# A change to a kernel

A Trainium2 kernel in raw Bass. Each change is traced through the code before it is run; then its result is given, and at the end why.

## The inputs

From the reference program:

~~~python
D_MODEL = 1024
BATCH = 1
SEQ = 1024
DEPTH = 1
DEC_BATCH = 8
DEC_SEQ = 16
PAST_LEN = 512
CHUNK = 64
Q_BLOCK = 128
EPS = 1e-6
ROPE_BASE = 10000.0
MLA_HEADS = 8
MLA_NOPE = 64
MLA_ROPE = 32
MLA_V = 64
MLA_Q_LORA = 256
MLA_KV_LORA = 128
MLA_SCALE = (MLA_NOPE + MLA_ROPE) ** -0.5
RET_HEADS = 4
RET_DK = 64
RET_DV = 64
RET_SCALE = RET_DK ** -0.5
SB_HEADS = 4
SB_HD = 64
SB_SCALE = SB_HD ** -0.5
MEM_TOKENS = 256
MEM_HEADS = 4
MEM_HD = 128
MEM_SCALE = MEM_HD ** -0.5
D_FF = 2816
CONV_W = 3
MLA_WIDTH = MLA_HEADS * MLA_V
RET_WIDTH = RET_HEADS * RET_DV
SB_WIDTH = SB_HEADS * SB_HD
MIX_WIDTH = MLA_WIDTH + RET_WIDTH + SB_WIDTH
IN_SIZES = (MLA_Q_LORA, MLA_KV_LORA, MLA_ROPE, RET_HEADS * RET_DK, RET_HEADS * RET_DK, RET_WIDTH, RET_WIDTH, SB_WIDTH, SB_WIDTH, SB_WIDTH)
IN_WIDTH = sum(IN_SIZES)
IN_SPLIT_POINTS = tuple(int(c) for c in np.cumsum(IN_SIZES)[:-1])
kernel_name = 'hybrid_mla_retention_stickbreak_streaming_step'
~~~

The reference program's inputs, by name, type and shape:

~~~text
x_prompt: float32 [1, 1024, 1024]
x_sample: float32 [8, 16, 1024]
cache_mla_ckv: float32 [1, 8, 512, 128]
cache_mla_kpe: float32 [1, 8, 512, 32]
state_ret: float32 [1, 8, 4, 64, 64]
cache_sb_k: float32 [1, 8, 512, 4, 64]
cache_sb_v: float32 [1, 8, 512, 4, 64]
cache_mem_k: float32 [1, 8, 256, 4, 128]
cache_mem_v: float32 [1, 8, 256, 4, 128]
state_ffn_conv: float32 [1, 8, 2, 5632]
mem_prompt: float32 [1, 256, 1024]
g_mix: float32 [1, 1024]
w_in: float32 [1, 1024, 2208]
g_q_lora: float32 [1, 256]
w_q_up: float32 [1, 256, 768]
g_kv_lora: float32 [1, 128]
w_kv_up: float32 [1, 128, 1024]
g_ret_norm: float32 [1, 256]
w_out: float32 [1, 1024, 1024]
g_mem_q: float32 [1, 1024]
g_mem_kv: float32 [1, 1024]
w_mem_q: float32 [1, 1024, 512]
w_mem_k: float32 [1, 1024, 512]
w_mem_v: float32 [1, 1024, 512]
w_mem_o: float32 [1, 512, 1024]
g_ffn: float32 [1, 1024]
w_ffn_up: float32 [1, 1024, 5632]
w_ffn_conv: float32 [1, 3, 5632]
b_ffn_conv: float32 [1, 5632]
w_ffn_down: float32 [1, 2816, 1024]
g_final: float32 [1024]
~~~

## The kernel

This version passes the check below. Parts that the changes do not touch are left out, as marked.

~~~python
from contextlib import ExitStack
import numpy as np
import concourse.bass as bass
from concourse import mybir
F32 = mybir.dt.float32
F32R = mybir.dt.float32r
ALU = mybir.AluOpType
ACT = mybir.ActivationFunctionType
AX = mybir.AxisListType
P = 128
D = 1024
KB = D // P
TP = 1024
DB, DS = 8, 16
TS = DB * DS
T = TP + TS
CH = 384
NCH = T // CH
PAST = 512
MEM = 256
DFF = 2816
NFF = DFF // P
# ... lines 23 to 28 left out
HD = 64
# ... lines 30 to 32 left out
NTILE = TP // P
# ... lines 34 to 39 left out
def passed(block):
    return IN_ORDER.index(block) + 1
W_MEM = 0
W_IN = W_MEM + 8
W_OUT = W_IN + NZ
W_MQ = W_OUT + KB
W_MO = W_MQ + GH
W_FFN = W_MO + 4
NGRP = NFF // 2
NW = W_FFN + 6 * NGRP
G_IN = 0
G_OUT = G_IN + NZ * NCH
G_MQ = G_OUT + KB * NCH
G_MO = G_MQ + GH * NCH
G_UP = G_MO + KB * NCH
UP_BEFORE = 2 * (NZ + KB + GH) + 5 * 4
EXT = 2 + TP + DB * (2 + DS)
CONSTS = (("g_mix", KB), ("g_mem_q", KB), ("g_mem_kv", KB), ("g_ffn", KB), ("g_final", KB),
          ("g_q", 2), ("g_kv", 1), ("g_ret", 2), ("decay128", 2), ("decay16", 2),
          ("b_conv", 2 * NFF), ("w_conv", 6 * NFF))
CONST_AT = {}
NCONST = 0
for _name, _n in CONSTS:
    CONST_AT[_name] = NCONST
    NCONST += _n
S_WIDTHS = (512, 512, 128)
# ... lines 66 to 72 stand in the diff
N_SB = len(STEPS)
FIRST, END, SB_S_STEP = [], [], []
for _i in range(NP):
    FIRST.append(len(STEPS))
    for _j in range(NTILE):
        STEPS.append(("mla", _i, _j))
        if (_i, _j) in SB_S_AFTER:
            SB_S_STEP.append(len(STEPS))
            STEPS.append(("sbs", SB_S_AFTER[_i, _j], PAST // P))
    END.append(len(STEPS))
# ... lines 83 to 87 left out
for _t, (_kind, _, _) in enumerate(STEPS):
    ITEM.append([])
    PREVIOUS.append([])
    RANK.append([])
    for _hh in range(n_heads(_t)):
        _of = "max" if _kind == "mla" else "masked"
        ITEM[-1].append(_n)
        PREVIOUS[-1].append(_last[_hh])
        RANK[-1].append(_count[_of])
# ... lines 97 to 125 left out
def build(nc, io):
    ctx = ExitStack()
    with ctx:
        def sem(name):
            return ctx.enter_context(nc.semaphore(name))
        base = (nc.sbuf_base + 63) // 64 * 64
        top = nc.sbuf_top
        ctx.enter_context(nc.sbuf_tensor("slab", [P, (top - base - 64) // 4], F32))
        class Region:
            def __init__(self, at, size):
                self.at, self.end = at, at + size
            def __call__(self, name, shape, dt=F32):
                size = 4 * int(np.prod(shape[1:]))
                t = nc.alloc_sbuf_tensor_at(name, list(shape), dt, offset=self.at)
                self.at += (size + 31) // 32 * 32
                assert self.at <= self.end, (name, self.at - self.end)
                return t
        ROW = 4 * T
        off_w = base
        off_s = off_w + 24576
        off_a = off_s + 31552
# ... lines 147 to 150 left out
        w_raw = r("w_raw", [P, 2, KB, P])
# ... lines 152 to 156 left out
        ones = r("ones", [P, P])
        bd = r("bd", [P, P])
        eps = r("eps", [P, 1])
# ... lines 160 to 165 left out
        rstd = r("rstd", [P, T])
        at_square = r.at
        square = r("square", [P, T])
        sumsq = r("sumsq", [P, T])
        assert off_a - r.at >= 0
        r = Region(off_a, off_b - off_a)
        act_hi = r("act_hi", [P, KB, T], F32R)
        act_lo = r("act_lo", [P, KB, T], F32R)
# ... lines 174 to 234 left out
        r = Region(off_b + Z_CQ * ROW, 2 * ROW)
        lat_pe += [r(f"lat_pe{n}", [P, PAST])[:] for n in range(2)]
        w_v = r("w_v", [P, MH * VD])
        o_lat = Region(at_pair[1], 4096)("o_lat", [P, DB, MH, DS])
        r = Region(off_b, NZ * ROW)
# ... lines 240 to 242 left out
        at_x = off_b + 10 * ROW
        x = Region(at_x, KB * ROW)("x", [P, KB, T])
        qm = Region(at_x, KB * ROW)("qm", [P, GH, T])
        r = Region(off_b, 8 * ROW)
        om_hi = r("om_hi", [P, GH, T], F32R)
        om_lo = r("om_lo", [P, GH, T], F32R)
        r = Region(off_a, off_b - off_a)
        m_prob = r("m_prob", [P, 2, GH * MEM])
        m_probT = r("m_probT", [P, 4, 512])
        mk_c = r("mk_c", [P, 2, 2, GH, MEM])
        mv_c = r("mv_c", [P, 2, 2, 2, GH * P])
        qm_pair = r("qm_pair", [P, 2, 2, GH, P])
        m_max = r("m_max", [P, 2, GH])
        m_sum = r("m_sum", [P, 2, GH])
        r = Region(off_b, 10 * ROW)
        s_hi = r("s_hi", [P, 2, T], F32R)
# ... lines 259 to 264 stand in the diff
        S = [ctx.enter_context(nc.psum_tensor(f"scores{i}", [P, 1024], F32)) for i in range(2)]
        bank = [S[i // 2][:, 512 * (i % 2):512 * (i % 2) + 512] for i in range(4)]
        bank += [ctx.enter_context(nc.psum_tensor(f"bank{i}", [P, 512], F32))[:] for i in range(4, 8)]
        def const(name, k=0, n=1, rows=slice(0, P)):
            return consts[rows, CONST_AT[name] + k:CONST_AT[name] + k + n]
        consts_in, m_loaded, rope_in, ret_in = sem("consts_in"), sem("m_loaded"), sem("rope_in"), sem("ret_in")
        x_loaded = [sem(f"x_loaded{i}") for i in range(4)]
        w_loaded = [sem(f"w_loaded{i}") for i in range(2)]
        stored_mkv, stored_skv, stored_ckv = sem("stored_mkv"), sem("stored_skv"), sem("stored_ckv")
        stored_state, stored_s0 = sem("stored_state"), sem("stored_s0")
        zero_set, w_rounded, w_split, w_used = sem("zero_set"), sem("w_rounded"), sem("w_split"), sem("w_used")
        g_done, g_evac = sem("g_done"), sem("g_evac")
        sum_ready, sum_used, rstd_ready = sem("sum_ready"), sem("sum_used"), sem("rstd_ready")
        setup_done = sem("setup_done")
        m_squared, m_gained, m_rounded, m_split = sem("m_squared"), sem("m_gained"), sem("m_rounded"), sem("m_split")
        mem_evac, memT_done, memv_ready = sem("mem_evac"), sem("memT_done"), sem("memv_ready")
        x_squared, x_rounded, x_summed, x_split = sem("x_squared"), sem("x_rounded"), sem("x_summed"), sem("x_split")
        lora_squared, lora_summed, lora_normed = sem("lora_squared"), sem("lora_summed"), sem("lora_normed")
        swapped, swap_used = sem("swapped"), sem("swap_used")
        dve_own, act_own = sem("dve_own"), sem("act_own")
        tokT_done, kd_ready, tok_ready = sem("tokT_done"), sem("kd_ready"), sem("tok_ready")
        ret_scores, ret_kept, ret_q, ret_o = sem("ret_scores"), sem("ret_kept"), sem("ret_q"), sem("ret_o")
        ret_o_evac, ret_kv, ret_state = sem("ret_o_evac"), sem("ret_kv"), sem("ret_state")
        v_own_ready, s0_new = sem("v_own_ready"), sem("s0_new")
        head_squared, gated, ret_done = sem("head_squared"), sem("gated"), sem("ret_done")
        w_pass_in, attn_in, kpe_rotated, kpe_swapped, kpe_ready, kpe_spread = (
            [sem("w_pass_in0"), sem("w_pass_in1")], sem("attn_in"), sem("kpe_rotated"), sem("kpe_swapped"), sem("kpe_ready"), sem("kpe_spread"))
        stored_kpe = sem("stored_kpe")
        proj_done, q_evac, kv_evac = sem("proj_done"), sem("q_evac"), sem("kv_evac")
        s_ready, row_max, sb_masked, exp_done, p_ready = (
            sem("s_ready"), sem("row_max"), sem("sb_masked"), sem("exp_done"), sem("p_ready"))
        pt_done, pv_done, o_evac = sem("pt_done"), sem("pv_done"), sem("o_evac")
        pt_copied = {"act": sem("pt_copied_act"), "dve": sem("pt_copied_dve")}
        sample_in, lat_in = sem("sample_in"), [sem(f"lat_in{b}") for b in range(DB)]
        bands_in, cache_in = sem("bands_in"), sem("cache_in")
        new_done, new_ready, o_heads, o_sample = sem("new_done"), sem("new_ready"), sem("o_heads"), sem("o_sample")
        rows_zero, rows_ready = sem("rows_zero"), sem("rows_ready")
        mix_rounded, mix_split = sem("mix_rounded"), sem("mix_split")
        xb_in, xb_out = [sem("xb_in0"), sem("xb_in1")], [sem("xb_out0"), sem("xb_out1")]
        ms_ready, m_row_max, m_exp, m_norm, mt_done, mt_copied, m_pv, om_rounded, om_split = (
            sem(n) for n in ("ms_ready", "m_row_max", "m_exp", "m_norm", "mt_done", "mt_copied", "m_pv",
# ... lines 306 to 317 stand in the diff
            return consts[:, bass.ds(blk + CONST_AT["b_conv"], 1)]
        def chunk_done(eng, slot, before, c):
            if c < NCH - 1:
                eng.wait_ge(g_done, before + c + 1)
            else:
                eng.wait_ge(w_used, slot + 1)
        def halves(block_of_z):
            return [(block_of_z, slice(0, 64)), (block_of_z, slice(64, P))]
        def frames(c):
            return slice(CH * c, CH * c + CH)
        def tile(c):
            return slice(P * c, P * c + P)
        class Own:
            def __init__(self, eng, s):
                self.eng, self.s, self.n, self.base = eng, s, 0, 0
# ... lines 333 to 335 left out
            def settle(self):
                self.eng.wait_ge(self.s, self.base + self.n)
            def enter(self, i, per):
                self.base, self.before, self.n, self.per = self.n + per * i, self.n, 0, per
            def leave(self, rounds):
                assert self.n == self.per, self.n
                self.base, self.n = 0, self.before + rounds * self.per
        block = ctx.enter_context(nc.Block())
        @block.sync
        def _(sp):
# ... lines 346 to 349 left out
            for k in range(2):
                sp.dma_start(w_raw[:, k], io["wstream"][k]).then_inc(w_loaded[k], 16)
            for i in range(4):
                sp.dma_start(x_in[:, 2 * i:2 * i + 2], io["xT"][:, 2 * i:2 * i + 2]).then_inc(x_loaded[i], 16)
            def stream(first, last):
                with sp.Fori(first // 2, last // 2) as i:
                    for k in range(2):
                        sp.wait_ge(w_split, 2 * i + k - 1)
                        src = io["wstream"][bass.ds(2 * i + k, 1)].rearrange("a p n -> (a p) n")
                        sp.dma_start(w_raw[:, k], src).then_inc(w_loaded[k], 16)
# ... lines 360 to 364 left out
            for n, block in enumerate(IN_ORDER):
                slot = W_IN + n
# ... lines 367 to 418 left out
            def load_rotary(b):
                first = 64 * (1 - b % 2)
# ... lines 421 to 437 left out
            stream(W_OUT, W_OUT + 4)
            stream(W_OUT + 4, W_FFN)
            sp.wait_ge(w_used, W_MO)
            def load_memory(p):
                sp.dma_start(mk_c[:, p % 2], io["mk_c"][p]).then_inc(m_cache_in[p % 2], 16)
                sp.dma_start(mv_c[:, p % 2], io["mv_c"][p]).then_inc(m_cache_in[p % 2], 16)
            load_memory(0)
            load_memory(1)
            for p in range(2, DB // 2):
                sp.wait_ge(m_pv, NTILE + p - 1)
                load_memory(p)
            sp.wait_ge(m_pv, NTILE + DB // 2)
            for k in range(2):
                sp.wait_ge(xb_out[k], 16 * KB // 2)
# ... lines 452 to 465 stand in the diff
            pool.memset(zero[:], 0.0).then_inc(zero_set, 1)
            pool.wait_ge(zero_set, 1)
            def split(k, rounded):
                pool.tensor_tensor(w_hi[:, k], w_raw[:, k], zero[:].unsqueeze(2).to_broadcast([P, KB, P]),
                                   ALU.add).then_inc(w_rounded, 1)
                pool.wait_ge(w_rounded, rounded)
                pool.tensor_tensor(w_lo[:, k], w_raw[:, k], w_hi[:, k].bitcast(F32),
                                   ALU.subtract).then_inc(w_split, 1)
            for k in range(2):
                pool.wait_ge(w_loaded[k], 16)
                split(k, k + 1)
            with pool.Fori(1, NW // 2) as i:
                for k in range(2):
# ... lines 479 to 484 stand in the diff
            def roots(q, width, dst, n_frames=None):
                for n, b, at, w in sum_chunks(q) if n_frames is None else [(q, 6 + q % 2, 0, n_frames)]:
                    act.wait_ge(sum_ready, n + 1)
                    act.activation(dst[:, at:at + w], bank[b][:, 0:w], ACT.Sqrt, bias=eps[:],
                                   scale=1.0 / width).then_inc(sum_used, 1)
            act.wait_ge(m_loaded, 16)
            act.activation(m_sq[:], m_in[:], ACT.Square).then_inc(m_squared, 1)
            act.wait_ge(m_gained, 1)
            act.activation(m_hi[:], m_in[:], ACT.Copy).then_inc(m_rounded, 1)
            act.wait_ge(setup_done, 2)
            roots(Q_MEM, D, m_rstd, MEM)
            act.wait_ge(consts_in, 48)
            for kb in range(KB):
                if kb % 2 == 0:
                    act.wait_ge(x_loaded[kb // 2], 16)
                if kb >= 1:
                    act.wait_ge(x_summed, kb)
                act.activation(square[:], x_in[:, kb], ACT.Square).then_inc(x_squared, 1)
                act.activation(act_hi[:, kb], x_in[:, kb], ACT.Copy, scale=const("g_mix", kb)).then_inc(x_rounded, 1)
            roots(Q_X, D, rstd)
            for t in range(2):
                act.wait_ge(memT_done, t + 1)
                act.activation(mem_v[:, t], bank[4 + t], ACT.Copy).then_inc(memv_ready, 1)
            def swap_halves(n):
                act.wait_ge(g_evac, NCH * passed(4 + n))
                if n:
                    act.wait_ge(swap_used, n)
                for r in range(0, P, 64):
                    act.activation(swap[r:r + 32], z[r + 32:r + 64, Z_RQ + n], ACT.Copy).then_inc(swapped, 1)
                    act.activation(swap[r + 32:r + 64], z[r:r + 32, Z_RQ + n], ACT.Copy).then_inc(swapped, 1)
            act.wait_ge(x_summed, KB)
            for n in range(4):
                swap_halves(n)
            act.wait_ge(g_evac, NCH * passed(9))
            act.activation(z[:, Z_RG:Z_RG + 2], z[:, Z_RG:Z_RG + 2], ACT.Silu).then_inc(gated, 1)
            act.wait_ge(swap_used, 4)
            for n in range(2):
                act.wait_ge(g_evac, NCH * passed(n))
# ... lines 523 to 558 left out
            def sb_sigmoids(t, hh):
# ... lines 560 to 565 left out
                act.activation(prob[:, t % 2, hh, 0:width], S[hh][:, 0:width], ACT.Sigmoid,
                               scale=HD ** -0.5).then_inc(exp_done, 1)
            def sample_sigmoids(t):
# ... lines 569 to 572 left out
                act.activation(prob[:, t % 2, 0, 0:width], S[0][:, 0:width], ACT.Sigmoid,
                               scale=HD ** -0.5).then_inc(exp_done, 1)
# ... lines 575 to 590 left out
            def copy_output(t):
                kind, i, j = STEPS[t]
                act.wait_ge(pv_done, t + 1)
                if kind == "sb":
                    for hh in range(2):
                        last = act.activation(mixed[0:64, 4 + 2 * i + hh, tile(j)], bank[6][64 * hh:64 * hh + 64, 0:P],
                                              ACT.Copy)
                elif kind == "sbs":
                    out = bank[6][:, 0:256].rearrange("p (b f n) -> p b f n", b=2, f=2)
                    for h in range(SH):
                        rows = slice(64 * (h % 2), 64 * (h % 2) + 64)
                        last = act.activation(mixed[0:64, 4 + h, TP + 2 * DS * i:TP + 2 * DS * (i + 1)].rearrange(
                            "p (b t) -> p b t", b=2), out[rows, :, h // 2, DS * h:DS * h + DS], ACT.Copy)
                else:
                    act.wait_ge(stored_s0, 16)
                    last = act.activation(mixed[:, i, tile(j)], bank[6][:, 0:P], ACT.Copy)
                last.then_inc(o_evac, 1)
            def stick_breaking_queries():
                act.wait_ge(rows_zero, 1)
                for h in range(SH):
                    rows = slice(64 * (h % 2), 64 * (h % 2) + 64)
                    last = act.activation(sb_rows[rows, :, h // 2, DS * h:DS * h + DS],
                                          z[rows, Z_SQ + h // 2, TP:T].rearrange("p (b t) -> p b t", b=DB), ACT.Copy)
                last.then_inc(rows_ready, 1)
            def evacuate_chunk(i, n):
# ... lines 616 to 631 left out
                else:
                    act.wait_ge(q_evac, evacuated(i, n, "dve"))
                    for hh in range(2):
                        act.activation(q_abs[:, :, 2 * i + hh], bank[7][:, P * hh:P * hh + P].rearrange(
                            "p (b t) -> p b t", b=DB), ACT.Copy)
                        for odd, rows in enumerate((slice(64, P), slice(0, 64))):
                            last = act.activation(q_pe[rows, odd::2, 2 * i + hh], q_pass[s][64:P, hh, TP:T].rearrange(
# ... lines 639 to 662 left out
            for n in range(DB + 2):
                if n < DB:
                    act.wait_ge(row_max, 2 * NP * NTILE + n + 1)
                    act.wait_ge(pt_done, MLA_S_GROUPS[n - 2][-1] + 1 if n >= 2 else GROUPS[N_STEPS - 2 + n][0][-1] + 1)
                    act.activation(prob[:, n % 2, 0, 0:width], S[n % 2][:, 0:width], ACT.Exp,
                                   bias=neg_max[:, n % 4:n % 4 + 1],
# ... lines 669 to 703 left out
            def memory_exp(n, heads):
# ... lines 705 to 707 left out
                for h in range(heads):
                    last = act.activation(m_prob[:, n % 2, h * MEM:h * MEM + MEM], S[n % 2][:, h * MEM:h * MEM + MEM],
                                          ACT.Exp, bias=m_max[:, n % 2, h:h + 1], accum_out=m_sum[:, n % 2, h:h + 1])
                last.then_inc(m_exp, 1)
            for n in range(NTILE + DB // 2 + 1):
                if n < NTILE + DB // 2:
                    memory_exp(n, GH if n < NTILE else 1)
                    p = n - NTILE + 2
                    if 0 <= p < DB // 2:
# ... lines 717 to 720 left out
                        for bb in range(2):
                            for h in range(GH):
                                at, frame = 64 * bb + DS * h, TP + DS * (2 * p + bb)
                                last = act.activation(qm_pair[:, p % 2, bb, h, at:at + DS],
                                                      qm[:, h, frame:frame + DS], ACT.Copy)
                        last.then_inc(qm_pair_ready, 1)
                if n >= 1:
                    c = n - 1
                    for g in range(2):
# ... lines 730 to 733 left out
                        act.activation(m_probT[:, 2 * (c % 2) + g, 0:w], bank[4 + g][:, 0:w], ACT.Copy).then_inc(mt_copied, 1)
                    act.wait_ge(m_pv, c + 1)
                    at, w = (P * c, P) if c < NTILE else (TP + 2 * DS * (c - NTILE), 2 * DS)
                    act.activation(om_hi[:, :, at:at + w], bank[6 + c % 2][:, 0:GH * w].rearrange(
                        "p (h n) -> p h n", h=GH), ACT.Copy).then_inc(om_rounded, 1)
# ... lines 739 to 741 left out
            roots(Q_FFN, D, rstd)
            def first_tap(m, ab):
                act.wait_ge(g_evac, G_UP + NCH * (2 * m + ab + 1))
                act.wait_ge(conv0_in, 16)
                blk = m + NFF * ab
                saved = conv_new[:, bass.ds(blk, 1)].rearrange("p a n -> p (a n)")
                act.activation(saved[:, 0:2], ext[:, ab, TP:TP + 2], ACT.Copy)
                act.activation(saved[:, 2:].rearrange("p (b r) -> p b r", b=DB), sample_rows(ext[:, ab], DS, 2), ACT.Copy)
                act.activation(conv[:, ab, 0:EXT - 2], ext[:, ab, 0:EXT - 2], ACT.Identity, bias=conv_bias(blk),
                               scale=conv_tap(blk, 0)).then_inc(tap0_done, 1)
            def activate(m):
# ... lines 753 to 776 stand in the diff
            dve.memset(ones[:], 1.0).then_inc(setup_done, 1)
            dve.memset(eps[:], EPS).then_inc(setup_done, 1)
            dve.wait_ge(m_loaded, 16)
            dve.wait_ge(consts_in, 48)
            dve.wait_ge(m_squared, 1)
            for kb in range(KB):
                last = dve.tensor_scalar(m_in[:, kb], m_in[:, kb], const("g_mem_kv", kb), None, ALU.mult)
            last.then_inc(m_gained, 1)
            dve.wait_ge(m_rounded, 1)
            dve.wait_ge(m_gained, 1)
            dve.tensor_tensor(m_lo[:], m_in[:], m_hi[:].bitcast(F32), ALU.subtract).then_inc(m_split, 1)
            dve.wait_ge(sum_used, Q_MEM + 1)
            dve.reciprocal(m_rstd[:], m_rstd[:]).then_inc(rstd_ready, 1)
            for kb in range(KB):
                dve.wait_ge(x_squared, kb + 1)
                if kb:
                    dve.wait_ge(x_summed, kb)
                    dve.tensor_tensor(sumsq[:], sumsq[:], square[:], ALU.add).then_inc(x_summed, 1)
                else:
                    dve.tensor_copy(sumsq[:], square[:]).then_inc(x_summed, 1)
                dve.wait_ge(x_rounded, kb + 1)
                dve.scalar_tensor_tensor(act_lo[:, kb], x_in[:, kb], const("g_mix", kb), act_hi[:, kb].bitcast(F32),
                                         ALU.mult, ALU.subtract).then_inc(x_split, 1)
            dve.wait_ge(rstd_ready, 1)
            with dve.Fori(0, 4) as i:
                for k in range(2):
                    dve.wait_ge(w_used, W_MEM + 2 * i + k + 1)
                    dve.tensor_tensor(mkv[:, bass.ds(2 * i + k, 1)].rearrange("p a n -> p (a n)"),
                                      bank[4 + k][:, 0:MEM], m_rstd[:], ALU.mult).then_inc(mem_evac, 1)
            dve.wait_ge(sum_used, Q_X + 3)
            dve.reciprocal(rstd[:], rstd[:]).then_inc(rstd_ready, 1)
            dve.wait_ge(rstd_ready, 2)
            def z_evacuate(blk):
                n = passed(blk) - 1
                for c in range(NCH):
# ... lines 812 to 816 left out
                    else:
                        for half, (row, first) in enumerate(HALVES[blk]):
                            mine = slice(64 * half, 64 * half + 64)
                            last = dve.tensor_tensor(z[first:first + 64, row, frames(c)], src[mine, 0:CH],
                                                     rstd[mine, frames(c)], ALU.mult)
                        last.then_inc(g_evac, 1)
            def rotate(n):
                scale = 1.0 if n < 2 else HD ** -0.5
# ... lines 825 to 895 left out
            for p in range(2):
                for half in range(2):
                    dve.wait_ge(ret_kv, NTILE + 2 * p + half + 1)
                    for _, rows in halves(p):
                        at = rows.start
                        src = bank[2 * p + half].rearrange("p (b n) -> p b n", b=4)[rows, :, at:at + HD]
                        dst = s0[rows, 4 * half:4 * half + 4, p, at:at + HD]
# ... lines 903 to 1060 left out
            for n in range(NTILE + DB // 2 + 2):
# ... lines 1062 to 1075 left out
                if n >= 2:
# ... lines 1077 to 1079 left out
                    dve.tensor_tensor(om_lo[:, :, at:at + w], bank[6 + c % 2][:, 0:GH * w].rearrange(
                        "p (h n) -> p h n", h=GH), om_hi[:, :, at:at + w].bitcast(F32), ALU.subtract).then_inc(om_split, 1)
            dve.wait_ge(x_in_again, 16)
            for m in range(KB):
                for c in range(NCH):
# ... lines 1085 to 1087 left out
                    else:
                        dve.wait_ge(w_used, W_MO + m // 2 + 1)
                    dve.tensor_tensor(x[:, m, frames(c)], bank[3 * (m % 2) + c][:, 0:CH], x[:, m, frames(c)],
                                      ALU.add).then_inc(g_evac, 1)
                residual(m, 2 * KB, x[:, m], "g_ffn")
            dve.wait_ge(sum_used, Q_FFN + 3)
            dve.reciprocal(rstd[:], rstd[:]).then_inc(rstd_ready, 1)
            dve.wait_ge(rstd_ready, 4)
            dve.memset(ext[:, :, 0:2], 0.0).then_inc(ext_zero, 1)
            dve.wait_ge(ext_zero, 1)
            dve.wait_ge(conv0_in, 16)
            def up_evacuate(m, ab, slot):
                blk = m + NFF * ab
                for c in range(2):
                    chunk_done(dve, slot, UP_BEFORE + 2 * (2 * m + ab), c)
                    dve.tensor_tensor(ext[:, ab, 2 + CH * c:2 + CH * c + CH], bank[3 * ab + c][:, 0:CH],
                                      rstd[:, frames(c)], ALU.mult).then_inc(g_evac, 1)
                chunk_done(dve, slot, UP_BEFORE + 2 * (2 * m + ab), 2)
                n = TP - 2 * CH
                dve.tensor_tensor(ext[:, ab, 2 + 2 * CH:2 + TP], bank[3 * ab + 2][:, 0:n], rstd[:, 2 * CH:TP], ALU.mult)
                dve.tensor_copy(sample_rows(ext[:, ab], 0, 2),
                                conv0[:, bass.ds(blk, 1)].rearrange("p a (b r) -> p (a b) r", b=DB))
                dve.tensor_tensor(sample_rows(ext[:, ab], 2, DS), bank[3 * ab + 2][:, n:CH].rearrange(
                    "p (b t) -> p b t", b=DB), rstd[:, TP:T].rearrange("p (b t) -> p b t", b=DB),
                    ALU.mult).then_inc(g_evac, 1)
            def more_taps(m, ab):
                dve.wait_ge(tap0_done, 2 * m + ab + 1)
                c = conv[:, ab, 0:EXT - 2]
                own_v(dve.scalar_tensor_tensor(c, ext[:, ab, 1:EXT - 1], conv_tap(m + NFF * ab, 1), c, ALU.mult, ALU.add))
# ... lines 1117 to 1150 stand in the diff
                more_taps(2 * i, 0)
# ... lines 1152 to 1179 stand in the diff
                for kb in range(n_kb):
                    for n, (w, x) in enumerate(((w_hi, hi), (w_hi, lo), (w_lo, hi))):
                        mm = pe.matmul(out, w[:, k, at + kb], x(kb), start=first and kb == 0 and n == 0,
                                       stop=last and kb == n_kb - 1 and n == 2)
                return mm
            def sums(q, weights, src):
                for n, b, at, w in sum_chunks(q):
                    if n >= 2:
                        pe.wait_ge(sum_used, n - 1)
                    pe.matmul(bank[b][:, 0:w], weights[:], src[:, at:at + w], start=True,
                              stop=True).then_inc(sum_ready, 1)
            pe.wait_ge(setup_done, 2)
            pe.wait_ge(m_squared, 1)
            for kb in range(KB):
                mm = pe.matmul(bank[6][:, 0:MEM], ones[:], m_sq[:, kb], start=kb == 0, stop=kb == KB - 1)
            mm.then_inc(sum_ready, 1)
            pe.wait_ge(m_split, 1)
            def memory_pair(first):
                for k in range(2):
                    pe.wait_ge(w_split, first + k + 1)
                    split_products(bank[4 + k][:, 0:MEM], k, 0, KB, lambda kb: m_hi[:, kb],
                                   lambda kb: m_lo[:, kb]).then_inc(w_used, 1)
            memory_pair(0)
            with pe.Fori(1, 4) as i:
# ... lines 1204 to 1211 left out
            pe.wait_ge(x_summed, KB)
# ... lines 1213 to 1215 left out
            def projection(k, slot, evacuated, hi, lo):
                pe.wait_ge(w_split, slot + 1)
                for c in range(NCH):
                    if evacuated is not None:
                        pe.wait_ge(g_evac, evacuated + c + 1)
                    mm = split_products(bank[3 * k + c][:, 0:CH], k, 0, KB, lambda kb: hi[:, kb, frames(c)],
                                        lambda kb: lo[:, kb, frames(c)])
                    mm.then_inc(g_done if c < NCH - 1 else w_used, 1)
# ... lines 1224 to 1452 left out
            for n in range(n_mem + 1):
# ... lines 1454 to 1469 left out
                if n >= 1:
                    c = n - 1
                    pe.wait_ge(m_norm, c + 1)
                    blocks = 4 if c < NTILE else 1
# ... lines 1474 to 1489 left out
                    else:
                        p = c - NTILE
                        for h in range(GH):
                            for bb in range(2):
                                for k in range(2):
                                    at = 64 * bb + DS * h
                                    mm = pe.matmul(out[:, 2 * DS * h + DS * bb:2 * DS * h + DS * bb + DS],
                                                   mv_c[:, p % 2, bb, k, tile(h)],
                                                   m_probT[:, 2 * (c % 2) + k, at:at + DS], start=k == 0, stop=k == 1)
                    mm.then_inc(m_pv, 1)
            pe.wait_ge(om_split, n_mem)
            for m in range(KB):
                k = (m // 2) % 2
                if m % 2 == 0:
                    pe.wait_ge(w_split, W_MO + m // 2 + 1)
                for c in range(NCH):
                    pe.wait_ge(g_evac, G_MO + 3 * (m - 2) + c + 1)
                    mm = split_products(bank[3 * (m % 2) + c][:, 0:CH], k, 4 * (m % 2), 4,
                                        lambda kb: om_hi[:, kb, frames(c)], lambda kb: om_lo[:, kb, frames(c)])
                    mm.then_inc(w_used if m % 2 and c == NCH - 1 else g_done, 1)
            pe.wait_ge(x_summed, 3 * KB)
            sums(Q_FFN, ones, sumsq)
            def down_projection(g, first_slot):
                pe.wait_ge(s_split, 2 * g + 2)
                for m in range(KB):
                    k = m // 4
                    if m % 4 == 0:
                        pe.wait_ge(w_split, first_slot + k + 1)
                    for c in range(NCH):
                        q = NCH * m + c
                        if q >= 2:
                            pe.wait_ge(d_evac, 3 * KB * g + q - 1)
                        split_products(bank[6 + q % 2][:, 0:CH], k, 2 * (m % 4), 2, lambda kb: s_hi[:, kb, frames(c)],
                                       lambda kb: s_lo[:, kb, frames(c)]).then_inc(w_used if q % 12 == 11 else d_done, 1)
# ... lines 1524 to 1539 stand in the diff
    return np.ascontiguousarray(x.T.reshape(-1, P, x.shape[0]).transpose(1, 0, 2))
def column_blocks(w):
    k, m = w.shape
    return w.reshape(k // P, P, m // P, P).transpose(2, 1, 0, 3)
def pack_w_in(w):
    cq, ckv, kpe, rq, rk, rv, rg, sq, sk, sv = np.split(w, np.cumsum((QL, KVL, ROPE) + (RH * HD,) * 7)[:-1], axis=1)
    swapped = kpe[:, rope_swap(ROPE)]
    parts = [cq, ckv, kpe, swapped, kpe, swapped, rq, rk, rg]
    for h in range(SH):
# ... lines 1549 to 1552 left out
def positions():
    return np.concatenate([np.arange(TP), np.tile(PAST + np.arange(DS), DB)]).astype(np.float64)
def layout(a):
    io = {}
# ... lines 1557 to 1563 left out
    slots.append(column_blocks(a["w_mem_o"][0]).reshape(4, 2, P, 4, P).transpose(0, 2, 1, 3, 4))
# ... lines 1565 to 1650 left out
    io = {k: nc.dram_tensor(k, v.shape, F32, kind="ExternalInput").ap() for k, v in arrays.items()}
    for name, shape in OUTS.items():
        io[name] = nc.dram_tensor(name, shape, F32, kind="ExternalOutput").ap()
# ... lines 1654 to 1657 left out
def assemble(r):
# ... lines 1659 to 1669 left out
    conv = r["o_conv"].transpose(2, 1, 0).reshape(2 + 2 * DB, 2 * DFF)
# ... lines 1671 to 1676 left out
~~~

## The check

Each version is built for the chip and then run in the instruction-level simulator with its race detector on. The run must end, and the outputs must be finite and agree with the reference within bounds. A version can fail by a data race, a semaphore race, a deadlock, NaN or inf, wrong values, a read of memory that it has not written, or a refusal by the build. The simulator fills memory that was never written with NaN and refuses most reads of bytes that still belong to an earlier tile.

## Change 1, to the kernel above

~~~diff
--- before.py
+++ after.py
@@ -66,7 +66,7 @@
 S_AT = (0, 512, 1024)
 def sum_chunks(first):
     return [(first + n, 6 + (first + n) % 2, S_AT[n], S_WIDTHS[n]) for n in range(3)]
-Q_MEM, Q_X, Q_CQ, Q_CKV, Q_HEAD, Q_MQ, Q_FFN, Q_FINAL = 0, 1, 4, 7, 10, 22, 25, 28
+Q_MEM, Q_X, Q_CQ, Q_CKV, Q_HEAD, Q_MQ, Q_FFN = 0, 1, 4, 7, 10, 22, 25
 NP = 4
 SB_S_AFTER = {(0, 4): 0, (1, 1): 1, (1, 6): 2, (2, 3): 3}
 STEPS = [("sb", p, j) for p in range(2) for j in range(NTILE)]
@@ -259,6 +259,15 @@
         s_lo = r("s_lo", [P, 2, T], F32R)
         ext = r("ext", [P, 2, EXT])
         conv = r("conv", [P, 2, EXT])
+        r = Region(at_square, 2 * ROW)
+        last_hi = [r("last_hi0", [P, T], F32R)]
+        last_lo = [r("last_lo0", [P, T], F32R)]
+        r = Region(off_a, 8 * ROW)
+        last_hi.append(r("last_hi1", [P, T], F32R))
+        last_lo.append(r("last_lo1", [P, T], F32R))
+        y_square = r("y_square", [P, 2, CH])
+        y_sumsq = r("y_sumsq", [P, T])
+        y_rstd = r("y_rstd", [P, T])
         r = Region(at_mkv, 12288)
         conv0 = r("conv0", [P, 2 * NFF, 2 * DB])
         conv_new = r("conv_new", [P, 2 * NFF, 2 + 2 * DB])
@@ -306,12 +315,18 @@
                              "om_rounded", "om_split"))
         m_cache_in, qm_zero, qm_pair_ready, x_in_again = ([sem("m_cache_in0"), sem("m_cache_in1")], sem("qm_zero"),
                                                           sem("qm_pair_ready"), sem("x_in_again"))
-        conv0_in, ext_zero, tap0_done, conv_done, silu_done, s_product, s_rounded, s_split, d_done, d_evac, y_ready = (
+        conv0_in, ext_zero, tap0_done, conv_done, silu_done, s_product, s_rounded, s_split, d_done, d_evac = (
             sem(n) for n in ("conv0_in", "ext_zero", "tap0_done", "conv_done", "silu_done", "s_product", "s_rounded",
-                             "s_split", "d_done", "d_evac", "y_ready"))
+                             "s_split", "d_done", "d_evac"))
+        y_squared, y_gained, y_summed, y_sums, y_roots, y_scaled = (
+            sem(n) for n in ("y_squared", "y_gained", "y_summed", "y_sums", "y_roots", "y_scaled"))
+        y_ready = {"pool": sem("y_ready_pool"), "dve": sem("y_ready_dve")}
         stored_conv, stored_y = sem("stored_conv"), sem("stored_y")
         def sample_rows(t, first, n):
             return t[:, TP + 2:EXT].rearrange("p (b r) -> p b r", b=DB)[:, :, first:first + n]
+        def final_blocks(c, eng):
+            by_pool = KB if c < NCH - 1 else 3
+            return range(by_pool) if eng == "pool" else range(by_pool, KB)
         def conv_tap(blk, tap):
             return consts[:, bass.ds(3 * blk + (CONST_AT["w_conv"] + tap), 1)]
         def conv_bias(blk):
@@ -452,14 +467,23 @@
             sp.dma_start(x[:], io["x_mid"]).then_inc(x_in_again, 16)
             sp.wait_ge(stored_mkv, 16)
             sp.dma_start(conv0[:], io["conv0"]).then_inc(conv0_in, 16)
-            stream(W_FFN, NW)
+            stream(W_FFN, NW - 6)
+            for n, block in enumerate((NW - 4, NW - 3, NW - 6, NW - 5, NW - 2, NW - 1)):
+                slot = NW - 6 + n
+                sp.wait_ge(w_split, slot - 1)
+                sp.dma_start(w_raw[:, slot % 2], io["wstream"][block]).then_inc(w_loaded[slot % 2], 16)
             sp.wait_ge(tap0_done, 2 * NFF)
             sp.dma_start(io["o_conv"], conv_new[:]).then_inc(stored_conv, 16)
-            for m in range(KB):
-                sp.wait_ge(y_ready, m + 1)
-                sp.dma_start(io["o_y"][:, m], x[:, m]).then_inc(stored_y, 16)
+            for c in range(NCH):
+                for eng in ("pool", "dve"):
+                    blocks = final_blocks(c, eng)
+                    done = sum(len(final_blocks(d, eng)) for d in range(c))
+                    for first in blocks[::4]:
+                        last = min(first + 4, blocks.stop)
+                        sp.wait_ge(y_ready[eng], done + last - blocks.start)
+                        sp.dma_start(io["o_y"][:, first:last, frames(c)], x[:, first:last, frames(c)]).then_inc(stored_y, 16)
             for stored, n in ((stored_mkv, 1), (stored_skv, 8), (stored_ckv, 1), (stored_state, 1), (stored_s0, 1),
-                              (stored_kpe, 1), (stored_conv, 1), (stored_y, KB)):
+                              (stored_kpe, 1), (stored_conv, 1), (stored_y, 7)):
                 sp.wait_ge(stored, 16 * n)
         @block.gpsimd
         def _(pool):
@@ -479,6 +503,12 @@
                     pool.wait_ge(w_loaded[k], 16 * i + 16)
                     pool.wait_ge(w_used, 2 * i + k - 1)
                     split(k, 2 * i + k + 1)
+            for c in range(NCH):
+                pool.wait_ge(y_scaled, c + 1)
+                for m in final_blocks(c, "pool"):
+                    pool.wait_ge(y_gained, KB * c + m + 1)
+                    pool.tensor_tensor(x[:, m, frames(c)], x[:, m, frames(c)], y_rstd[:, frames(c)],
+                                       ALU.mult).then_inc(y_ready["pool"], 1)
         @block.scalar
         def _(act):
             own_a = Own(act, act_own)
@@ -753,24 +783,37 @@
                 act.wait_ge(conv_done, 2 * m + 1)
                 act.wait_ge(conv0_in, 16)
                 act.activation(conv[:, 0, 0:EXT - 2], conv[:, 0, 0:EXT - 2], ACT.Silu).then_inc(silu_done, 1)
-            def round_product(m, kb):
+            def round_product(m, dst):
                 act.wait_ge(s_product, m + 1)
                 act.wait_ge(conv0_in, 16)
-                act.activation(s_hi[:, kb, 0:TP], conv[:, 0, 0:TP], ACT.Copy)
-                act.activation(s_hi[:, kb, TP:T].rearrange("p (b t) -> p b t", b=DB), sample_rows(conv[:, 0], 0, DS),
+                act.activation(dst[:, 0:TP], conv[:, 0, 0:TP], ACT.Copy)
+                act.activation(dst[:, TP:T].rearrange("p (b t) -> p b t", b=DB), sample_rows(conv[:, 0], 0, DS),
                                ACT.Copy).then_inc(s_rounded, 1)
-            with act.Fori(0, NGRP) as i:
+            def hidden_block(m, dst):
+                first_tap(m, 0)
+                activate(m)
+                first_tap(m, 1)
+                round_product(m, dst)
+            with act.Fori(0, NGRP - 1) as i:
                 for kb in range(2):
-                    first_tap(2 * i + kb, 0)
-                    activate(2 * i + kb)
-                    first_tap(2 * i + kb, 1)
-                    round_product(2 * i + kb, kb)
-            for m in range(KB):
-                act.wait_ge(d_evac, 3 * KB * (NGRP - 1) + 3 * (m + 1))
-                if m:
-                    act.wait_ge(x_summed, 3 * KB + m)
-                act.activation(square[:], x[:, m], ACT.Square).then_inc(x_squared, 1)
-            roots(Q_FINAL, D, rstd)
+                    hidden_block(2 * i + kb, s_hi[:, kb])
+            for kb in range(2):
+                hidden_block(2 * (NGRP - 1) + kb, last_hi[kb])
+            def final_root(c):
+                act.wait_ge(y_sums, c + 1)
+                act.activation(y_rstd[:, frames(c)], bank[c][:, 0:CH], ACT.Sqrt, bias=eps[:], scale=1.0 / D).then_inc(y_roots, 1)
+            for c in range(NCH):
+                for m in range(KB):
+                    q = KB * c + m
+                    act.wait_ge(d_evac, 3 * KB * (NGRP - 1) + q + 1)
+                    if q >= 2:
+                        act.wait_ge(y_summed, q - 1)
+                    act.activation(y_square[:, q % 2], x[:, m, frames(c)], ACT.Square).then_inc(y_squared, 1)
+                    act.activation(x[:, m, frames(c)], x[:, m, frames(c)], ACT.Copy,
+                                   scale=const("g_final", m)).then_inc(y_gained, 1)
+                    if c and m == 4:
+                        final_root(c - 1)
+            final_root(NCH - 1)
         @block.vector
         def _(dve):
             own_v = Own(dve, dve_own)
@@ -1117,34 +1160,31 @@
                 own_v.settle()
                 dve.scalar_tensor_tensor(c, ext[:, ab, 2:EXT], conv_tap(m + NFF * ab, 2), c, ALU.mult,
                                          ALU.add).then_inc(conv_done, 1)
-            def gate(m, kb):
+            def gate(m, hi, lo):
                 dve.wait_ge(silu_done, m + 1)
                 dve.wait_ge(conv_done, 2 * m + 2)
                 dve.tensor_tensor(conv[:, 0, 0:EXT - 2], conv[:, 0, 0:EXT - 2], conv[:, 1, 0:EXT - 2],
                                   ALU.mult).then_inc(s_product, 1)
                 dve.wait_ge(s_rounded, m + 1)
-                dve.tensor_tensor(s_lo[:, kb, 0:TP], conv[:, 0, 0:TP], s_hi[:, kb, 0:TP].bitcast(F32), ALU.subtract)
-                dve.tensor_tensor(s_lo[:, kb, TP:T].rearrange("p (b t) -> p b t", b=DB), sample_rows(conv[:, 0], 0, DS),
-                                  s_hi[:, kb, TP:T].bitcast(F32).rearrange("p (b t) -> p b t", b=DB),
+                dve.tensor_tensor(lo[:, 0:TP], conv[:, 0, 0:TP], hi[:, 0:TP].bitcast(F32), ALU.subtract)
+                dve.tensor_tensor(lo[:, TP:T].rearrange("p (b t) -> p b t", b=DB), sample_rows(conv[:, 0], 0, DS),
+                                  hi[:, TP:T].bitcast(F32).rearrange("p (b t) -> p b t", b=DB),
                                   ALU.subtract).then_inc(s_split, 1)
-            def down_accumulate(g, slot, after_block=None):
-                for m in range(KB):
-                    for c in range(NCH):
-                        q = NCH * m + c
-                        if q % 12 < 11:
-                            dve.wait_ge(d_done, 22 * g + q - q // 12 + 1)
-                        else:
-                            dve.wait_ge(w_used, slot + q // 12 + 1)
-                        dve.tensor_tensor(x[:, m, frames(c)], bank[6 + q % 2][:, 0:CH], x[:, m, frames(c)],
-                                          ALU.add).then_inc(d_evac, 1)
-                    if after_block:
-                        after_block(m)
+            def down_accumulate(g, slot, chunks=range(KB * NCH)):
+                for q in chunks:
+                    m, c = q // NCH, q % NCH
+                    if q % 12 < 11:
+                        dve.wait_ge(d_done, 22 * g + q - q // 12 + 1)
+                    else:
+                        dve.wait_ge(w_used, slot + q // 12 + 1)
+                    dve.tensor_tensor(x[:, m, frames(c)], bank[6 + q % 2][:, 0:CH], x[:, m, frames(c)],
+                                      ALU.add).then_inc(d_evac, 1)
             for kb in range(2):
                 for ab in range(2):
                     up_evacuate(kb, ab, W_FFN + 2 * kb + ab)
                     more_taps(kb, ab)
-                gate(kb, kb)
-            with dve.Fori(1, NGRP) as i:
+                gate(kb, s_hi[:, kb], s_lo[:, kb])
+            with dve.Fori(1, NGRP - 1) as i:
                 own_v.enter(i - 1, 4)
                 slot = 6 * i + (W_FFN - 2)
                 up_evacuate(2 * i, 0, slot)
@@ -1152,28 +1192,55 @@
                 up_evacuate(2 * i, 1, slot + 1)
                 down_accumulate(i - 1, slot + 2)
                 more_taps(2 * i, 1)
-                gate(2 * i, 0)
+                gate(2 * i, s_hi[:, 0], s_lo[:, 0])
                 for ab in range(2):
                     up_evacuate(2 * i + 1, ab, slot + 4 + ab)
                     more_taps(2 * i + 1, ab)
-                gate(2 * i + 1, 1)
-                own_v.leave(NGRP - 1)
-            def final_sum(m):
-                if m >= 0:
-                    dve.wait_ge(x_squared, 3 * KB + m + 1)
-                    if m:
-                        dve.wait_ge(x_summed, 3 * KB + m)
-                        dve.tensor_tensor(sumsq[:], sumsq[:], square[:], ALU.add).then_inc(x_summed, 1)
-                    else:
-                        dve.tensor_copy(sumsq[:], square[:]).then_inc(x_summed, 1)
-            down_accumulate(NGRP - 1, NW - 2, lambda m: final_sum(m - 1))
-            final_sum(KB - 1)
-            dve.wait_ge(sum_used, Q_FINAL + 3)
-            dve.reciprocal(rstd[:], rstd[:]).then_inc(rstd_ready, 1)
-            dve.wait_ge(rstd_ready, 5)
-            for m in range(KB):
-                dve.scalar_tensor_tensor(x[:, m], x[:, m], const("g_final", m), rstd[:], ALU.mult,
-                                         ALU.mult).then_inc(y_ready, 1)
+                gate(2 * i + 1, s_hi[:, 1], s_lo[:, 1])
+                own_v.leave(NGRP - 2)
+            i = NGRP - 1
+            slot = NW - 8
+            for kb in range(2):
+                up_evacuate(2 * i + kb, 0, slot + 2 * kb)
+                more_taps(2 * i + kb, 0)
+                up_evacuate(2 * i + kb, 1, slot + 2 * kb + 1)
+                if kb == 0:
+                    more_taps(2 * i, 1)
+                    gate(2 * i, last_hi[0], last_lo[0])
+            down_accumulate(i - 1, slot + 4, range(0, 4))
+            more_taps(2 * i + 1, 1)
+            down_accumulate(i - 1, slot + 4, range(4, 10))
+            gate(2 * i + 1, last_hi[1], last_lo[1])
+            down_accumulate(i - 1, slot + 4, range(10, KB * NCH))
+            def final_sum(q):
+                c, m = q // KB, q % KB
+                dve.wait_ge(y_squared, q + 1)
+                if m:
+                    dve.wait_ge(y_summed, q)
+                    dve.tensor_tensor(y_sumsq[:, frames(c)], y_sumsq[:, frames(c)], y_square[:, q % 2],
+                                      ALU.add).then_inc(y_summed, 1)
+                else:
+                    dve.tensor_copy(y_sumsq[:, frames(c)], y_square[:, q % 2]).then_inc(y_summed, 1)
+            def final_scale(c):
+                dve.wait_ge(y_roots, c + 1)
+                dve.reciprocal(y_rstd[:, frames(c)], y_rstd[:, frames(c)]).then_inc(y_scaled, 1)
+            for q in range(NCH * KB):
+                c, m = q // KB, q % KB
+                dve.wait_ge(d_done, 22 * (NGRP - 1) + q + 1)
+                dve.tensor_tensor(x[:, m, frames(c)], bank[6 + q % 2][:, 0:CH], x[:, m, frames(c)],
+                                  ALU.add).then_inc(d_evac, 1)
+                if q:
+                    final_sum(q - 1)
+                if c and m == 5:
+                    final_scale(c - 1)
+            final_sum(NCH * KB - 1)
+            final_scale(NCH - 1)
+            dve.wait_ge(y_scaled, NCH)
+            c = NCH - 1
+            for m in final_blocks(c, "dve"):
+                dve.wait_ge(y_gained, KB * c + m + 1)
+                dve.tensor_tensor(x[:, m, frames(c)], x[:, m, frames(c)], y_rstd[:, frames(c)],
+                                  ALU.mult).then_inc(y_ready["dve"], 1)
         @block.tensor
         def _(pe):
             def split_products(out, k, at, n_kb, hi, lo, first=True, last=True):
@@ -1524,16 +1591,31 @@
             pe.wait_ge(x_split, 3 * KB)
             for u in range(4):
                 projection(u % 2, W_FFN + u, G_UP + NCH * (u - 2), act_hi, act_lo)
-            with pe.Fori(1, NGRP) as i:
+            with pe.Fori(1, NGRP - 1) as i:
                 slot = 6 * i + (W_FFN - 2)
                 for ab in range(2):
                     projection(ab, slot + ab, 12 * i + (G_UP + NCH * (ab - 2)), act_hi, act_lo)
                 down_projection(i - 1, slot + 2)
                 for ab in range(2):
                     projection(ab, slot + 4 + ab, 12 * i + (G_UP + NCH * ab), act_hi, act_lo)
-            down_projection(NGRP - 1, NW - 2)
-            pe.wait_ge(x_summed, 4 * KB)
-            sums(Q_FINAL, ones, sumsq)
+            slot = NW - 8
+            for u in range(4):
+                projection(u % 2, slot + u, 12 * (NGRP - 1) + G_UP + NCH * (u - 2), act_hi, act_lo)
+            down_projection(NGRP - 2, slot + 4)
+            def final_sums(c):
+                pe.wait_ge(y_summed, KB * (c + 1))
+                pe.matmul(bank[c][:, 0:CH], ones[:], y_sumsq[:, frames(c)], start=True, stop=True).then_inc(y_sums, 1)
+            pe.wait_ge(s_split, 2 * NGRP)
+            pe.wait_ge(w_split, NW)
+            for c in range(NCH):
+                for m in range(KB):
+                    q = KB * c + m
+                    pe.wait_ge(d_evac, 3 * KB * (NGRP - 1) + q - 1)
+                    split_products(bank[6 + q % 2][:, 0:CH], m // 4, 2 * (m % 4), 2, lambda kb: last_hi[kb][:, frames(c)],
+                                   lambda kb: last_lo[kb][:, frames(c)]).then_inc(d_done, 1)
+                    if c and m == 2:
+                        final_sums(c - 1)
+            final_sums(NCH - 1)
 def rope_swap(n):
     return np.roll(np.arange(n), -(n // 2))
 def feature_major(x):
~~~

### Trace

1. Hunks in order.
   - `Q_FINAL` goes.
   - New buffers `last_hi0`/`last_lo0` lie over `square`/`sumsq`. `last_hi1`, `last_lo1`, `y_square`, `y_sumsq`, `y_rstd` lie at `off_a`, over `act_hi`.
   - Seven more semaphores net; `y_ready` splits by engine; `final_blocks` is new.
   - SP: the last six weight slots are permuted; the output is stored in seven pieces.
   - Pool: final scaling of `x`.
   - ACT: last group peeled; square, gain and root per chunk, reading banks 0 to 2.
   - DVE: last group peeled, down-accumulation of group 9 split, final loop chunk-major.
   - PE: the same peel, final projection chunk-major in banks 6 and 7, sums into banks 0 to 2.

2. Space. ROW is 4608 bytes, a multiple of 32, so `last_hi0` and `last_lo0` fill exactly 2*ROW. At `off_a`: 4608+4608+3072+4608+4608 = 21504, below 36864. `s_hi`, `s_lo`, `ext`, `conv` sit at `off_b`, and `x` at `off_b + 10*ROW`; neither overlaps. `rstd` lies before `at_square` and stays intact.

3. Weight order. NGRP = 11. In the old order at i = 10, slot = NW-8: up, up, down 9 (NW-6, NW-5), up (NW-4, NW-3), down 10 (NW-2, NW-1). SP now fills slots NW-6..NW-1 from blocks NW-4, NW-3, NW-6, NW-5, NW-2, NW-1. PE runs `projection(u % 2, slot + u, ...)` on NW-8..NW-5 and `down_projection(NGRP - 2, slot + 4)` on NW-4, NW-3, then uses both last slots. Blocks match users. `sp.wait_ge(w_split, slot - 1)` equals the loop's `2 * i + k - 1`.

4. Does the missing `w_used` for the last two slots starve anyone? Pool's split of NW-1 waits `w_used >= NW-2`. Slots up to NW-3 each give one, the last being down 9's q = 23. Nothing printed waits for more.

5. Could PE and DVE deadlock around group 9's down pass? DVE evacuates q 0..3, runs `more_taps(21,1)`, evacuates 4..9, then `gate(21)`. PE's q = 11 needs `d_evac >= 216+10`, which q = 9 supplies. The gate needs only ACT (`silu_done`, `s_rounded`) and DVE's own counts, not PE. Then 10..23 follow. PE then waits `s_split >= 22`, given by that gate. No cycle. `d_done` for g = 9 starts at 198, and q = 11 waits `w_used >= NW-3`, the use of slot NW-4.

6. Counts in the peel. `conv_done` runs 41, 42, 43, 44 for (20,0), (20,1), (21,0), (21,1); `activate(20)` wants 41, `gate(20)` 42, `activate(21)` 43, `gate(21)` 44. `Own`: nine trips, `leave(NGRP - 2)` = 9. PE's `g_evac` expression with u-2 equals the old pair ab-2 and ab. ACT's loop covers m = 0..19, and the peel 20 and 21.

7. Does the earlier gate overwrite operands still in use? `gate(20)` now precedes down 9, which reads `s_hi`/`s_lo`; the new products go to `last_*`, so those stay. For `ext[:,1]`, `up_evacuate(21,1)` follows `more_taps(20,1)`, which waited `tap0_done`. ACT's `first_tap(21,0)` rewrites `conv[:,0]` only after `g_evac` from an evacuation queued behind `gate(20)`; VectorE is a strict FIFO in the Trainium skill's PSUM page.

8. Are the overlaid bytes free? `last_hi1` over `act_hi`: ACT writes after `s_product` 22, set after `up_evacuate(21,1)` saw `w_used >= NW-4`, the end of the last projection. `last_lo1`, `y_sumsq`, `y_square`, `y_rstd` come later by the same chain. `square`/`sumsq`: PE's `sums(Q_FFN)` read is covered by `sum_ready`, which ACT's `roots(Q_FFN)` waited, and by DVE's `sum_used` wait; PE itself had waited `x_summed >= 3 * KB`. Both `last_*` pieces write 0:TP and TP:T, so every column PE reads is written, rounded into F32R by ACT or DVE.

9. Final PE loop. 240 evacuations precede it. q = 0 waits `d_evac >= 239`: group 9's q = 22, the former bank 6 user, is read. q = 1 waits 240 for bank 7. q = 2 waits 241. The last, q = 23, waits 262, that is q = 21. Weights `m // 4`, `2 * (m % 4)` match the old form, and `w_split >= NW` covers both. DVE waits `d_done >= 220+q+1`; ten earlier groups gave 22 each.

10. Square and sum chain. ACT at q waits `d_evac >= 240+q+1` and `y_summed >= q-1`, so `y_square[:, q % 2]` is free once sum q-2 is done. `final_sum(q)` waits `y_squared >= q+1` and, for m > 0, `y_summed >= q`, ordering its in-place add. ACT's square reads `x`, then its Copy rewrites `x`. DVE no longer reads that chunk until `y_gained`.

11. Roots, tested for a cycle at c = 1. PE after q = 10 waits `y_summed >= 8`, given by DVE in iteration q = 8. ACT after q = 12 waits `y_sums >= 1`; that only needs PE past q = 10. DVE in iteration q = 13 waits `y_roots >= 1` after `final_sum(12)`; ACT's q = 12 needs `d_evac >= 253` and `y_summed >= 11`, both already given. At the end `final_sum(23)` gives 24, PE sums into bank 2, ACT roots it, DVE inverts it. Banks 0 to 2 were last evacuated by DVE before these y_summed increments, and each is written once and read only after `y_sums`, so no bank meets two engines.

12. Scaling. Pool waits `y_scaled >= c+1` and `y_gained >= 8c+m+1`, SBUF operands only, legal for GpSimd. Only m 0..2 of chunk 2 fall to Pool; DVE takes 3..7, after `y_scaled >= 3`. The pieces are disjoint. The value is (x·g)·rstd, with `const("g_final", m)` a [P,1] scale for Copy, as `g_mix` is.

13. Stores. Pool waits are 4, 8, 12, 16, 19; DVE's are 4 and 5; chunks 0 and 1 give empty DVE ranges. Seven DMAs match `(stored_y, 7)`. The `y_ready` split leaves one incrementer per semaphore. The removed `rstd_ready` 5 and `x_summed` 4*KB have no printed waiter left.

14. Weighing. The riskiest new access is ACT's `last_hi1` write over `act_hi`, closed by `chunk_done`'s `eng.wait_ge(w_used, slot + 1)` in `up_evacuate(21,1)` ahead of the gate. Next is the bank 6/7 hand-over, closed by `3 * KB * (NGRP - 1) + q - 1`. No fault was found, so the forecast is a pass.

Verdict before the run: it passes the check (chance of passing: 90 in 100).

### Result

The version passed the check. It also gave the right result on a Trainium2 chip.

## Why change 1 passed

A near version was refused by the build:

~~~text
ValueError: I-493: Engine Pool is invalid for TensorScalarPtr instruction. Must be DVE. A scalar_tensor_tensor runs only on the Vector engine (DVE), and the compiler refuses the program. Use nc.vector.scalar_tensor_tensor
  line 1733, in kernel: build(nc, io)
  line 488, in build: @block.gpsimd
  line 509, in _: pool.scalar_tensor_tensor(x[:, m, frames(c)], x[:, m, frames(c)], const("g_final", m),
~~~

From that version to this one:

~~~diff
--- before.py
+++ after.py
@@ -319,6 +319,6 @@
             sem(n) for n in ("conv0_in", "ext_zero", "tap0_done", "conv_done", "silu_done", "s_product", "s_rounded",
                              "s_split", "d_done", "d_evac"))
-        y_squared, y_summed, y_sums, y_roots, y_scaled = (
-            sem(n) for n in ("y_squared", "y_summed", "y_sums", "y_roots", "y_scaled"))
+        y_squared, y_gained, y_summed, y_sums, y_roots, y_scaled = (
+            sem(n) for n in ("y_squared", "y_gained", "y_summed", "y_sums", "y_roots", "y_scaled"))
         y_ready = {"pool": sem("y_ready_pool"), "dve": sem("y_ready_dve")}
         stored_conv, stored_y = sem("stored_conv"), sem("stored_y")
@@ -507,6 +507,7 @@
                 pool.wait_ge(y_scaled, c + 1)
                 for m in final_blocks(c, "pool"):
-                    pool.scalar_tensor_tensor(x[:, m, frames(c)], x[:, m, frames(c)], const("g_final", m),
-                                              y_rstd[:, frames(c)], ALU.mult, ALU.mult).then_inc(y_ready["pool"], 1)
+                    pool.wait_ge(y_gained, KB * c + m + 1)
+                    pool.tensor_tensor(x[:, m, frames(c)], x[:, m, frames(c)], y_rstd[:, frames(c)],
+                                       ALU.mult).then_inc(y_ready["pool"], 1)
         @block.scalar
         def _(act):
@@ -809,4 +810,6 @@
                         act.wait_ge(y_summed, q - 1)
                     act.activation(y_square[:, q % 2], x[:, m, frames(c)], ACT.Square).then_inc(y_squared, 1)
+                    act.activation(x[:, m, frames(c)], x[:, m, frames(c)], ACT.Copy,
+                                   scale=const("g_final", m)).then_inc(y_gained, 1)
                     if c and m == 4:
                         final_root(c - 1)
@@ -1197,5 +1200,5 @@
                 own_v.leave(NGRP - 2)
             i = NGRP - 1
-            slot = NW - 6
+            slot = NW - 8
             for kb in range(2):
                 up_evacuate(2 * i + kb, 0, slot + 2 * kb)
@@ -1236,6 +1239,7 @@
             c = NCH - 1
             for m in final_blocks(c, "dve"):
-                dve.scalar_tensor_tensor(x[:, m, frames(c)], x[:, m, frames(c)], const("g_final", m),
-                                         y_rstd[:, frames(c)], ALU.mult, ALU.mult).then_inc(y_ready["dve"], 1)
+                dve.wait_ge(y_gained, KB * c + m + 1)
+                dve.tensor_tensor(x[:, m, frames(c)], x[:, m, frames(c)], y_rstd[:, frames(c)],
+                                  ALU.mult).then_inc(y_ready["dve"], 1)
         @block.tensor
         def _(pe):
@@ -1595,5 +1599,5 @@
                 for ab in range(2):
                     projection(ab, slot + 4 + ab, 12 * i + (G_UP + NCH * ab), act_hi, act_lo)
-            slot = NW - 6
+            slot = NW - 8
             for u in range(4):
                 projection(u % 2, slot + u, 12 * (NGRP - 1) + G_UP + NCH * (u - 2), act_hi, act_lo)
~~~

The change could most easily have broken at the last scaling, which is shared with Pool. Each block of `x` needs two factors, `const("g_final", m)` and `y_rstd`. The near version applied both in one `pool.scalar_tensor_tensor`, and the build refused it: "Engine Pool is invalid for TensorScalarPtr instruction. Must be DVE." That rule comes from the message.

Here ACT applies the gain with an `ACT.Copy` whose `scale=const("g_final", m)` is a per-partition operand. Pool is left with `pool.tensor_tensor(..., ALU.mult)` on SBUF operands, an elementwise form that the Trainium skill's GPSIMD page gives for that engine. The in-place split needs a new order, and `pool.wait_ge(y_gained, KB * c + m + 1)` gives it; DVE has the same wait.

The diff also moves `slot` from `NW - 6` to `NW - 8` on DVE and PE. The loop's formula at i = 10 gives W_FFN + 58 = NW - 8. By count, with `NW - 6` PE would wait for `w_split` NW - 5 while only NW - 8 uses had been counted, and Pool's split of slot NW - 6 needs NW - 7: a likely hang, not run, because the refusal came first.

The trace in hindsight. Step 12 decided it: Pool's final operation is a plain multiply of SBUF operands, legal for GpSimd, with the gain already applied on ACT and `y_gained` waited for. Step 3 closed the other place where the near version differs, by running PE on NW-8..NW-5. The recounts agree: 21504 bytes at `off_a`, 239 and 262 for `d_evac`, 220 for `d_done`, 19 and 5 for `y_ready`, seven stores.

Step 8 calls `square` and `sumsq` free while `residual` is left out, so that part rests on the printed waits around it. The pass settles steps 5 and 11 for a cycle in the simulator, and the chip's right result is reported separately.

To carry over. When work moves to Pool, check that the exact instruction form is allowed on that engine: a multiply by a scalar and a tensor in one `scalar_tensor_tensor` is not. If it is split over two engines in place, check the wait between the halves.
